# A change to a kernel

A Trainium2 kernel in raw Bass. Each change is traced through the code before it is run; then its result is given, and at the end why.

## The inputs

From the reference program:

~~~python
D_MODEL = 1024
BATCH = 1
SEQ = 256
DEPTH = 2
SC_WIDTH = D_MODEL // 2
SC_KERNEL = 3
MLA_HEADS = 8
MLA_NOPE = 64
MLA_ROPE = 32
MLA_V = 64
MLA_Q_RANK = 384
MLA_KV_RANK = 256
ROPE_BASE = 10000.0
Q_BLOCK = 128
IN_COLS = 3 * SC_WIDTH + MLA_Q_RANK + MLA_KV_RANK + MLA_ROPE
MIX_WIDTH = SC_WIDTH + MLA_HEADS * MLA_V
CONF_KERNEL = 31
CONF_WIDTH = D_MODEL
D_FF = 4 * D_MODEL
N_EVEN = (DEPTH + 1) // 2
N_ODD = DEPTH // 2
EPS = 1e-6
DEPTH_2 = 1
HEAD_DIM = 64
ROPE_THETA = 10000.0
NORM_EPS = 1e-6
NEG_INF = -1e30
DIFF_HEADS = 4
DIFF_V_DIM = 2 * HEAD_DIM
DIFF_WIDTH = DIFF_HEADS * DIFF_V_DIM
NSA_HEADS = 8
NSA_KV_GROUPS = 2
NSA_HEADS_PER_GROUP = NSA_HEADS // NSA_KV_GROUPS
NSA_WIDTH = NSA_HEADS * HEAD_DIM
KV_COLS = NSA_KV_GROUPS * HEAD_DIM
CMP_BLOCK = 32
CMP_STRIDE = 16
CMP_HIDDEN = 4 * HEAD_DIM
SLC_BLOCK = 64
SLC_TOPK = 16
WINDOW = 512
NSA_Q_BLOCK = 64
N_BRANCHES = 3
MIX_WIDTH_2 = DIFF_WIDTH + NSA_WIDTH
_drawn_inputs = setup_inputs
def setup_inputs(seed=0):
    out = dict(first_inputs(seed))
    for name, value in second_inputs(seed + 1).items():
        if name != "x":
            out[name + "_2"] = value
    return out
def setup_inputs(seed=0):
    import zlib
    import numpy as np
    out = dict(_drawn_inputs(seed))
    spreads = {}
    factors = {'even_q_norm': 8.0,
     'even_kv_norm': 7.534,
     'odd_b_pw1': 3.904,
     'odd_ln_b': 4.138,
     'lambda_q1_2': 200.0,
     'lambda_q2_2': 8.0,
     'lambda_k2_2': 8.0,
     'diff_subln_2': 3.244,
     'k_cmp_pos_2': 64.0,
     'v_cmp_pos_2': 4.585,
     'ffn_post_norm_2': 3.014,
     'lambda_k1_2': 8.0,
     'k_cmp_w1_2': 5.223,
     'k_cmp_w2_2': 5.025}
    for name, (base, spread) in spreads.items():
        noise = np.random.default_rng([zlib.crc32(name.encode()), seed]).standard_normal(out[name].shape)
        drawn = base * np.exp(spread * noise) if base else spread * noise
        out[name] = jnp.asarray(drawn.astype(out[name].dtype))
    for name, factor in factors.items():
        out[name] = (out[name] * factor).astype(out[name].dtype)
    return out
~~~

## The kernel

This version passes the check below. Parts that the changes do not touch are left out, as marked.

~~~python
from contextlib import ExitStack
import numpy as np
import concourse.bass as bass
from concourse import mybir
F32 = mybir.dt.float32
F32R = mybir.dt.float32r
BF16 = mybir.dt.bfloat16
I32 = mybir.dt.int32
ALU = mybir.AluOpType
ACT = mybir.ActivationFunctionType
AX = mybir.AxisListType.X
ds = bass.ds
P = 128
T = 256
M = T // P
D = 1024
KD = D // P
# ... lines 18 to 32 left out
HD = 64
DH = 4
# ... lines 35 to 37 left out
PIECE = 2048
RING = 4
# ... lines 40 to 83 left out
    both = np.arange(FFT) < FFT - 2
    for i, (first, end) in enumerate(SPANS):
        at = tokens[i] - (first - CONV_PAD)
        inside = (at >= 0) & (at < FFT)
        c[:, C_FWD + i * P:C_FWD + (i + 1) * P] = np.where(inside[:, None], wave(is_sin, at), 0.0)
        at = tokens[i] - first
# ... lines 90 to 104 left out
FIRST = {}
_n = 0
for _name, _count in STAGES:
    FIRST[_name] = _n
    _n += _count
W_IN_WIDE = (FIRST["w_in_gate"], FIRST["w_in_conv"], FIRST["w_in_conv"] + 2)
# ... lines 111 to 114 left out
        self.eng, self.sem, self.count, self.turn, self.per = eng, sem, 0, None, 0
    def link(self, ins):
        self.count += 1
        ins.then_inc(self.sem, 1)
        self.eng.wait_ge(self.sem, self.count if self.turn is None else self.turn * self.per + self.count)
    def enter(self, turn, per):
        self.turn, self.per, self.at = turn, per, self.count
# ... lines 122 to 124 left out
        self.turn = None
def two_blocks(nc, a, out):
    with ExitStack() as ctx:
# ... lines 128 to 130 left out
        def S(name):
            if name not in sems:
                sems[name] = ctx.enter_context(nc.semaphore(name))
            return sems[name]
        raw = [sb(f"raw{i}", [P, PIECE]) for i in range(RING)]
        w_hi = [sb(f"w_hi{i}", [P, PIECE], F32R) for i in range(RING)]
        w_lo = [sb(f"w_lo{i}", [P, PIECE], F32R) for i in range(RING)]
        x = sb("x_res", [P, M, D])
        act_hl = sb("act_hl", [P, KD, 2 * T], F32R)
        hl2 = sb("hl2", [P, 5, 2 * T], F32R)
        nrm = sb("nrm", [P, M, D])
        gain = [sb(f"gain{i}", [P, D]) for i in range(4)]
# ... lines 143 to 161 left out
        gsum, usum = AR(2048, 2, T), AR(2560, 2, T)
        esum = AR(3072, 2, T)
# ... lines 164 to 199 left out
        kT2 = AR(6144, 2, 2, T)
        dv = AR(8192, M, 512)
# ... lines 202 to 205 left out
        def kcv_at(h, a_):
            return 512 * (1 - h) + 256 * a_
        vsel = nrm[:, 1, 0:512].rearrange("p (h d) -> p h d", h=8)
# ... lines 209 to 211 left out
        hidrep = nrm[:, 0, 256:512].rearrange("p (c h n) -> p c h n", c=2, h=8)
        hid_kv = nrm[:, 0, 512:632]
        hidc, hidv = (hid_kv[:, 60 * i:60 * i + 60].rearrange("p (c n) -> p c n", c=2) for i in range(2))
        hid_th = nrm[:, 0, 640:760]
        hpre = nrm[:, 1, 512:768]
        kcT = nrm[:, 0, 896:926]
        w2k = sb("w2k", [P, 2, 2, HD])
        w2v = sb("w2v", [P, 2, HD])
# ... lines 220 to 235 left out
        mix_factor, half_factor = st[:, 190:192], st[:, 110:112]
        ff_factor, factor_row = st[:, 188:190], AR(3584, T)
# ... lines 238 to 253 left out
        Z_GROUPS = ((0, 1), (1, 1), (2, 2), (4, 2), (6, 2))
# ... lines 255 to 265 left out
            return col[:, 0, VC[name] + i:VC[name] + i + n]
# ... lines 267 to 272 stand in the diff
        def tall_out(bank, m, width=1024):
# ... lines 274 to 285 left out
        FIRST_STEPS = ((0, 0, 2), (0, 2, 2), (1, 0, 4), (0, 4, 4), (1, 4, 2), (1, 6, 2))
# ... lines 287 to 304 left out
        w_in_2, w_out_2 = view_k(a["w_in_2"][0]), view_k(a["w_out_2"][0])
# ... lines 306 to 324 left out
                    pw1[:, 4 * h:4 * h + 4, g, 256 * b:256 * b + 256] for g in range(2)])
# ... lines 326 to 332 stand in the diff
                piece[FIRST["cmp"] + 2 * a_ + h] = (8, 256, [cmp1[a_][:, 8 * h:8 * h + 8, :]])
# ... lines 334 to 353 left out
        with nc.Block() as block:
            @block.sync
            def _(sp):
                def load(n):
                    k, w, srcs = piece[n]
                    if FIRST["w_out_2"] <= n < FIRST["w_out_2"] + 4:
                        sp.wait_ge(S("pe_piece"), n - back(n) + 1)
# ... lines 361 to 363 left out
                    for i, src in enumerate(srcs):
                        part = w // len(srcs)
# ... lines 366 to 485 left out
            def _(gp):
                me = Steps(gp, S("pool_step"))
                cursor = [0]
                def hi(n):
                    gp.wait_ge(S(f"landed{slot_of(n)}"), landed_at(n))
                    if n >= back(n):
                        gp.wait_ge(S("pe_piece"), n - back(n) + 1)
                    w = width_of(n)
                    gp.tensor_scalar(w_hi[slot_of(n)][:, 0:w], raw[slot_of(n)][:, 0:w], 1.0, 0.0,
                                     ALU.mult, ALU.add).then_inc(S("w_hi"), 1)
                def hi_until(n):
                    while cursor[0] <= min(n, N_PIECES - 1):
                        hi(cursor[0])
                        cursor[0] += 1
# ... lines 500 to 537 left out
                def gains_product(at, g):
                    for q in (g, g + 1):
                        gp.wait_ge(S(f"gain{q % 4}"), 16 * (q // 4 + 1))
                    gp.tensor_tensor(both_gains[at], gain[g % 4][:, :], gain[(g + 1) % 4][:, :], ALU.mult)\
                        .then_inc(S("both_gains"), 1)
# ... lines 543 to 555 left out
                        gp.tensor_scalar(half_factor, mix_factor, 0.5, None, ALU.mult).then_inc(S("mix_factor"), 1)
# ... lines 557 to 591 left out
                for i, (gate, row) in enumerate(((gate_b, first_row), (gate_c, first_row_2))):
# ... lines 593 to 600 stand in the diff
                        gp.memset(rawb, 0.0).then_inc(S("bias_zero"), 1)
# ... lines 602 to 630 left out
                for par in range(2):
                    ins = gp.tensor_tensor(gate_one[:, par], one.unsqueeze(1).to_broadcast([P, 4, 2, 15]),
# ... lines 633 to 647 stand in the diff
                for par in range(2):
# ... lines 649 to 669 left out
                with gp.Fori(1, FF_BLOCKS - 2) as i:
                    for j in range(3):
# ... lines 672 to 675 left out
                        gp.wait_ge(S("pe_piece"), i * 3 + (q - FF_RING + 1))
# ... lines 677 to 684 left out
            def _(dve):
# ... lines 686 to 694 left out
                def lo_until(n):
                    while cursor[0] <= min(n, N_PIECES - 1):
                        lo(cursor[0])
                        cursor[0] += pieces_at(cursor[0])
# ... lines 699 to 710 left out
                def piece_done(n, turn=0, per=0):
                    dve.wait_ge(S("pe_piece"), turn * per + n + 1)
# ... lines 713 to 900 left out
                for i, quarter in enumerate((0.25, 0.0)):
# ... lines 902 to 909 left out
                    tsc(red, red, -3.1415925, None, ALU.max).then_inc(S("angles"), 1)
# ... lines 911 to 921 left out
                link(tsc(subln, subln, 1.0 - LAM_INIT, None, ALU.mult))
                link(dve.tensor_copy(mask_id[:, :], ident))
# ... lines 924 to 930 stand in the diff
                    stt(lat[:, m, 0:QR], ps[:, ACC + 2 * m, 0:QR], rs4[:, m:m + 1], bc[:, 0:QR], ALU.mult, ALU.mult)
                    stt(lat[:, m, QR:QR + KVR], ps[:, ACC + 2 * m + 1, 0:KVR], rs4[:, 2 + m:3 + m],
# ... lines 933 to 935 left out
                for m in range(M):
                    next_rstd()
# ... lines 938 to 944 stand in the diff
                    tt(hl2[:, k:k + n, T:2 * T], turned(ACC, k, n), hl2[:, k:k + n, 0:T].bitcast(F32),
# ... lines 946 to 949 left out
                dve.wait_ge(S("wide_read"), 6)
# ... lines 951 to 1147 left out
                dve.wait_ge(S("mix_factor"), 1)
# ... lines 1149 to 1161 left out
                tsc(gates[:, :, :], gates[:, :, :], 1.0, 0.5, ALU.add, ALU.mult).then_inc(S("gates"), 1)
# ... lines 1163 to 1173 left out
                rope_heads(tall_out(UP, 1), 1, 16, dqk[:, 1])
# ... lines 1175 to 1181 stand in the diff
                    link(tt(nqt[m][:, :, 2, :], ta[:, :, 0, :], tb[:, :, 0, :], ALU.add))
# ... lines 1183 to 1189 stand in the diff
                            hidv[:, c, :].rearrange("p (g n) -> p g n", g=2).unsqueeze(2).to_broadcast([P, 2, 4, 15]))
                    ins.then_inc(S("hidc"), 1)
                HEADS = DH + NH
                pcv = nrm[:, 0, 0:256].rearrange("p (r n) -> p r n", n=16)[:, :, 0:15]
                def row_max(u):
                    b, bank = u % 2, score_bank(u)
                    dve.wait_ge(S("att_scores"), u + 1)
                    if u >= 2:
                        dve.wait_ge(S("att_exp"), u - 1)
                    dve.tensor_reduce(nmx[b][:, 0:2], ps[:, bank:bank + 2, 0:128], AX, ALU.max, negate=True)
                    dve.tensor_reduce(nmx[b][:, 2:4], ps[:, bank:bank + 2, 128:384], AX, ALU.max, negate=True)\
                        .then_inc(S("att_max"), 1)
                def weigh(u):
                    b = u % 2
                    dve.wait_ge(S("att_exp"), u + 1)
# ... lines 1205 to 1213 left out
                    else:
# ... lines 1215 to 1218 left out
                        for m, c in enumerate((slice(0, 128), slice(128, 384))):
                            for a_ in range(2):
                                ins = tsc(p2[b][:, a_, c], p2[b][:, a_, c], cf[b][:, 2 * m + a_:2 * m + a_ + 1], None,
                                          ALU.mult)
# ... lines 1223 to 1230 stand in the diff
                    dve.wait_ge(S("cscores"), 1)
# ... lines 1232 to 1239 left out
                    tt(pcv, pcv, cmx.unsqueeze(2).to_broadcast([P, 16, 15]), ALU.subtract).then_inc(S("cshift"), 1)
                def compressed_weigh():
                    dve.wait_ge(S("cexp"), 1)
                    link(dve.tensor_reduce(crs, pcv, AX, ALU.add))
                    dve.reciprocal(crs, crs).then_inc(S("crs"), 1)
# ... lines 1245 to 1270 stand in the diff
                row_max(DH + 4)
                weigh(DH + 3)
# ... lines 1273 to 1280 left out
                for j in range(2):
                    his[0] += 1
                    dve.wait_ge(S("act_hi"), his[0])
                    stt(act_hl[:, 2 * j:2 * j + 2, T:2 * T], turned(ACC + 2, 2 * j, 2), subln,
                        act_hl[:, 2 * j:2 * j + 2, 0:T].bitcast(F32), ALU.mult, ALU.subtract).then_inc(S("act_lo"), 1)
# ... lines 1286 to 1288 left out
                lo_until(n + 19)
# ... lines 1290 to 1305 stand in the diff
                def ff_lo(i, dst=hl2):
                    dve.wait_ge(S("ff_hi"), i + 1)
# ... lines 1308 to 1315 stand in the diff
                    me.enter(i, 1)
# ... lines 1317 to 1333 left out
            def _(act):
# ... lines 1335 to 1343 left out
                def piece_done(n, turn=0, per=0):
                    act.wait_ge(S("pe_piece"), turn * per + n + 1)
# ... lines 1346 to 1348 left out
                def hi(n):
                    act.wait_ge(S(f"landed{slot_of(n)}"), landed_at(n))
                    if n >= back(n):
                        act.wait_ge(S("pe_piece"), n - back(n) + 1)
                    act.wait_ge(S("w_hi"), n)
                    w = width_of(n)
                    f(w_hi[slot_of(n)][:, 0:w], raw[slot_of(n)][:, 0:w], ACT.Copy).then_inc(S("w_hi"), pieces_at(n))
# ... lines 1356 to 1426 left out
                def first_high(i):
                    m, k0, n = FIRST_STEPS[i]
# ... lines 1429 to 1432 left out
                def second_piece_half(j):
# ... lines 1434 to 1436 left out
                    f(w_hi[1][:, c], raw[1][:, c], ACT.Copy).then_inc(S("w_hi" if j else "front_hi"), 1)
# ... lines 1438 to 1443 left out
                hi(2)
                hi(3)
# ... lines 1446 to 1453 stand in the diff
                            .then_inc(S("half_copied"), 1)
# ... lines 1455 to 1467 left out
                for c0, c1, i in ((0, QR, 0), (QR, QR + KVR, 2)):
                    for m in range(M):
                        f(lat[:, m, c0:c1], ps[:, ACC + 2 * m + i // 2, 0:c1 - c0], ACT.Square,
                          scale=1.0 / (c1 - c0) ** 0.5, accum_out=ss4[:, i + m:i + m + 1]).then_inc(S("lat_ssq"), 1)
                spread = ps[:, ACC:ACC + 4, :].rearrange("p (m b) n -> p m b n", m=2)[:, :, 1, 320:320 + P]
                f(first_row, spread, ACT.Copy)
                f(first_row_2, spread, ACT.Square).then_inc(S("first_rows"), 1)
# ... lines 1475 to 1477 left out
                for i, (k, n) in enumerate(((0, 2), (2, 2), (4, 1))):
                    act.wait_ge(S("lat_turned"), i + 1)
                    f(hl2[:, k:k + n, 0:T], turned(ACC, k, n), ACT.Copy).then_inc(S("lat_hi"), 1)
# ... lines 1481 to 1499 left out
                def pair_out(h, sem, bank, k0):
                    act.wait_ge(S(sem), h + 1)
                    act_high(ps[:, bank, 0:T].unsqueeze(1), k0, 1)
# ... lines 1503 to 1633 left out
                act.wait_ge(S("mix_factor"), 1)
                act.wait_ge(S("roped"), 1)
                for m in range(M):
                    src = tall_out(ACC, m)[:, 0:792]
                    scale = mix_factor[:, m:m + 1]
                    f(vsw[:, m, :, :], src[:, 256:768].rearrange("p (a v n) -> p a v n", a=2, v=2)[:, :, 1, :], ACT.Copy,
                      scale=scale)
# ... lines 1641 to 1647 left out
                for j in range(2):
                    act.wait_ge(S("kd_turned"), j + 1)
                    f(kT2[:, j, :, :], ps[:, ACC + j, :].rearrange("p (g t) -> p g t", g=2), ACT.Copy)\
                        .then_inc(S("kT2"), 1)
                act.wait_ge(S("kd_turned"), 4)
                for par in range(2):
                    ins = f(kcv[64 * par:64 * par + 64, :, :], turned_windows(par), ACT.Copy)
# ... lines 1655 to 1670 stand in the diff
                        f((nqT, nqT_swap)[swap][:, 2 * j:2 * j + 2, :], ps[:, ACC + 2 + j, :].rearrange("p (h t) -> p h t", h=2), ACT.Copy,
                          scale=HD ** -0.5).then_inc(S("nqT"), 1)
                def diff_out(u):
                    act.wait_ge(S("att_out"), u + 1)
                    scale = [rinv[u % 4][:, 2 * m:2 * m + 1] for m in range(M)]
                    for m in range(M):
                        f(od[:, 2 * u + m, :], ps[:, UP + 3, m * P:(m + 1) * P], ACT.Copy, scale=scale[m])
                    for m in range(M):
                        ins = f(od_junk[:, m, :], ps[:, UP + 3, m * P:(m + 1) * P], ACT.Square, scale=scale[m],
                                accum_out=ss8[:, 2 * u + m:2 * u + m + 1])
                    ins.then_inc(S("od"), 1)
                HEADS = DH + NH
                def exponentials(u):
                    b, bank = u % 2, score_bank(u)
                    act.wait_ge(S("att_max"), u + 1)
                    if u >= 2:
                        act.wait_ge(S("att_turned"), u - 1)
                    for m, c in enumerate((slice(0, 128), slice(128, 384))):
                        for j in range(2):
                            k = 2 * m + j
                            ins = f(p2[b][:, j, c], ps[:, bank + j, c], ACT.Exp, bias=nmx[b][:, k:k + 1],
                                    accum_out=rsum[b][:, k:k + 1])
                    ins.then_inc(S("att_exp"), 1)
                def probs_turned(u):
                    act.wait_ge(S("att_turned"), u + 1)
                    if u >= DH + 4:
                        act.wait_ge(S("att_out"), DH + (u - DH) // 2 - 1)
                    elif 2 <= u < DH + 2:
                        act.wait_ge(S("att_out"), u - 1)
                    if u < DH:
                        f(pt2[u % 2][:, 0, :], ps[:, UP + 2, 0:384], ACT.Copy).then_inc(S("att_pT"), 1)
# ... lines 1702 to 1724 stand in the diff
                probs_turned(DH)
                exponentials(DH + 2)
# ... lines 1727 to 1738 left out
                for j in range(2):
                    turns[0] += 1
# ... lines 1741 to 1752 stand in the diff
                    for j in range(2):
                        if j == 0:
                            act.wait_ge(S("front_out"), 2 * MLP_BLOCKS + i + 1)
                        else:
# ... lines 1757 to 1767 stand in the diff
                    act.wait_ge(S("ff_hidden"), i + 1)
                    f(dst[:, 0:2, 0:T], hb[:, 0:2, :], ACT.Copy, scale=0.5).then_inc(S("ff_hi"), 1)
# ... lines 1770 to 1784 left out
            def _(pe):
                def mm(o, l, r, start, stop):
                    return pe.matmul(o, l, r, start=start, stop=stop, skip_group_check=True)
                def turn(o, src):
                    return pe.transpose(o, src, ident[0:src.shape[0], 0:src.shape[0]])
                def keep_warm(bank, n):
                    for _ in range(n):
                        mm(ps[:, bank, :], mask_id[:, :], mask_neg[:, :].unsqueeze(1).to_broadcast([P, 4, P]), True, True)
                def arrived(n, turn_=0, per=0):
# ... lines 1794 to 1800 stand in the diff
                    for c0 in range(0, cols // P, 2):
                        if read:
                            pe.wait_ge(S(read[0]), read[1 + c0 // 2])
                        for part in range(2):
                            if c0 == 0:
                                pe.wait_ge(S("w_hi" if part == 0 else "w_split"), turn_ * per + n + 1)
                            for c in (c0, c0 + 1):
                                s = slice(c * P, (c + 1) * P)
                                for kk in range(k):
                                    act_k = moving[:, lhs_k0 + kk, :]
                                    if part == 0:
                                        mm(ps[:, bank + c, 0:width], wh[:, kk, s], act_k, first and kk == 0, False)
                                    else:
# ... lines 1814 to 1820 stand in the diff
                        pe.wait_ge(S("w_hi"), n + 1)
                    else:
                        arrived(n, turn_, per)
                    wh = w_hi[slot_of(n)][:, 0:k * cols].rearrange("p (k n) -> p k n", k=k)
                    wl = w_lo[slot_of(n)][:, 0:k * cols].rearrange("p (k n) -> p k n", k=k)
                    for parts in ((0, 2), (1,)) if low_last else ((0, 1, 2),):
                        if parts == (1,):
                            arrived(n, turn_, per)
                        for kk in range(k):
                            if k_waits:
                                need_lows(k_waits[kk])
                            for m in tiles:
                                h = lhs[:, lhs_k0 + kk, m * P:(m + 1) * P]
                                l = lhs[:, lhs_k0 + kk, T + m * P:T + (m + 1) * P]
                                for part in parts:
                                    lt, w = ((h, wh), (h, wl), (l, wh))[part]
# ... lines 1837 to 1842 left out
                    if free:
                        ins.then_inc(S("pe_piece"), 1)
                    return ins
                def tall_by_tile(n, lhs, first=False, waits=None, turn_bank=None):
# ... lines 1847 to 1960 left out
                turn(ps[:, UP + 2, 0:KD], gain_rows).then_inc(S("gain_turned"), 1)
# ... lines 1962 to 1978 left out
                for j, (k, kn) in enumerate(TALL_K):
                    tall(FIRST["w_in_tall"] + j, ACC, act_hl, k, j == 0, j == 2, kn, A_COLS, split=QR)
                    if j == 1:
                        pe.wait_ge(S("rstd"), 2)
                        for m in range(M):
                            mm(ps[:, ACC + 2 * m + 1, 320:320 + P], rs_pre[:, m:m + 1].to_broadcast([P, P]), ident,
                               False, True)
# ... lines 1986 to 1992 stand in the diff
                            for kk in range(k, k + kn):
# ... lines 1994 to 2002 left out
                pe.wait_ge(S("wide_read"), 6)
# ... lines 2004 to 2084 left out
                def mlp(n0, s):
# ... lines 2086 to 2088 left out
                    def up(n, i, per, turn_=None):
# ... lines 2090 to 2096 stand in the diff
                    up(n0 + 2, 0, 0)
# ... lines 2098 to 2116 left out
                def pw_part(n, h, m, bank, parts, by_lows=False, first=False):
                    wh, wl = pv_hl(w_hi, n), pv_hl(w_lo, n)
                    for kk in range(4):
# ... lines 2120 to 2123 left out
                        for lt, w in [((high, wh), (low, wh), (high, wl))[i] for i in parts]:
                            ins = mm(ps[:, bank, :], lt, w[:, kk, :], first, h == 1 and kk == 3)
                            first = False
# ... lines 2127 to 2226 left out
                for m in range(M):
# ... lines 2228 to 2233 left out
                    for j in range(4):
# ... lines 2235 to 2239 left out
                        if m == 1 and j < 2:
                            narrow(j, 1, True).then_inc(S("pe_piece"), 1)
                lows[0] += TILE_LOWS
                for j in range(2, 4):
                    arrived(n + j)
                    narrow(j, 0, True)
                    narrow(j, 1, True).then_inc(S("pe_piece"), 1)
                kd = tok2.rearrange("p (m a n) -> p m a n", m=2, a=8)
                for q in range(4):
                    if q == 3:
                        pe.wait_ge(S("roped"), 1)
                        pe.wait_ge(S("gate_e"), 1)
                        for j, kind in enumerate((1, 2, 0, 3)):
                            for g in range(2):
                                for m in range(M):
# ... lines 2255 to 2263 stand in the diff
                    for m in range(M):
# ... lines 2265 to 2291 stand in the diff
                    ins.then_inc(S("hid_turned"), 1)
                def turn_queries(swap):
                    pe.wait_ge(S("nq_roped"), 2)
                    for h in range(4):
                        if swap and h % 2 == 0:
                            pe.wait_ge(S("nqT"), h // 2 + 1)
                        for m in range(M):
                            ins = turn(ps[:, ACC + 2 + h // 2, (h % 2) * T + m * P:(h % 2) * T + (m + 1) * P],
                                       nqt[m][:, h].rearrange("p b d -> p (b d)")[:, HD * swap:HD * swap + P])
                        if h % 2:
                            ins.then_inc(S("nq_turned"), 1)
# ... lines 2303 to 2315 left out
                def scores_of(u):
# ... lines 2317 to 2319 left out
                    elif u < DH:
# ... lines 2321 to 2329 stand in the diff
                        pairs = [(dqkT[64 * j:64 * j + 64, u, :], dqkT[64 * j:64 * j + 64, 4 + u, :]) for j in range(2)]
# ... lines 2331 to 2336 left out
                def turn_of(u):
                    pe.wait_ge(S("att_probs"), u + 1)
                    if u < DH:
                        pe.wait_ge(S("dqkT"), 4)
                        if u:
                            pe.wait_ge(S("att_pT"), u)
                        ins = turn_probs(UP + 2, p2[u % 2][:, 0, :])
                    else:
                        if u == DH:
                            pe.wait_ge(S("cscores_read"), 1)
                        else:
                            pe.wait_ge(S("att_pT"), u)
                        for j in range(2):
                            ins = turn_probs(4 + j, p2[u % 2][:, j, :])
                    ins.then_inc(S("att_turned"), 1)
                def out_of(u):
# ... lines 2353 to 2358 stand in the diff
                    mm(o[:, 128:256], pt[:, 128:256], dv[:, 0, u * P:(u + 1) * P], True, False)
                    ins = mm(o[:, 128:256], pt[:, 256:384], dv[:, 1, u * P:(u + 1) * P], False, True)
                    ins.then_inc(S("att_out"), 1)
                def out_of_pair(p):
# ... lines 2363 to 2377 left out
                    ins.then_inc(S("att_out"), 1)
                def compressed_kv():
# ... lines 2380 to 2389 stand in the diff
                    pe.wait_ge(S("kcT"), 1)
                    pe.wait_ge(S("vsel"), 1)
                    pe.wait_ge(S("att_exp"), DH)
# ... lines 2393 to 2399 left out
                def turn_compressed():
                    pe.wait_ge(S("pcm"), 1)
                    pe.wait_ge(S("od"), DH)
# ... lines 2403 to 2428 stand in the diff
                out_of(3)
# ... lines 2430 to 2443 left out
                pe.wait_ge(S("att_exp"), DH + 7)
# ... lines 2445 to 2456 left out
                tall_by_tile(FIRST["w_out_2"] + 1, [(act_hl, 2), (act_hl, 4), (act_hl, 6)],
                             waits=[None, None, ("act_lo", lows[0])], turn_bank=TURN_BANK[5])
                f0 = FIRST["ffn"]
                def gate_up(n, i, per):
# ... lines 2461 to 2467 stand in the diff
                pe.wait_ge(S("factor_row"), 1)
# ... lines 2469 to 2485 left out
                ninth(1, 1).then_inc(S("pe_piece"), 1)
                tenth(1, 1).then_inc(S("pe_piece"), 1)
# ... lines 2488 to 2501 left out
~~~

## The check

Each version is built for the chip and then run in the instruction-level simulator with its race detector on. The run must end, and the outputs must be finite and agree with the reference within bounds. A version can fail by a data race, a semaphore race, a deadlock, NaN or inf, wrong values, a read of memory that it has not written, or a refusal by the build. The simulator fills memory that was never written with NaN and refuses most reads of bytes that still belong to an earlier tile.

## Change 1, to the kernel above

~~~diff
--- before.py
+++ after.py
@@ -267,6 +267,8 @@
         ps = ctx.enter_context(nc.psum_tensor("ps", [P, 8, 512], F32))
         ACC, UP = 0, 4
         TURN_BANK = (ACC, ACC, ACC, ACC, UP, ACC)
+        cmp_ps, hid_ps = ps[:, ACC, 0:256], ps[:, ACC + 3, 0:120]
+        kc_ps, vc_ps = ps[:, ACC + 3, 128:158], ps[:, ACC + 3, 192:256]
         PW_BANKS = ((4, 5), (1, 3), (4, 5), (4, 5))
         SPEC = 6
         FILTER = (SPEC, ACC)
@@ -326,7 +328,7 @@
         W2C = [(2048, 792), (0, 1024), (1024, 1024)]
         for c, (n0, n) in enumerate(W2C):
             for j in range(4):
-                k0, kn, c0, cn = (4 * (j % 2), 4, n0 + 512 * (j // 2), 512) if c == 2 else (2 * j, 2, n0, n)
+                k0, kn, c0, cn = (4 * (j % 2), 4, n0 + 512 * (1 - j // 2), 512) if c == 2 else (2 * j, 2, n0, n)
                 piece[FIRST["w_in_2"] + 4 * c + j] = (kn, cn, [w_in_2[:, k0:k0 + kn, c0:c0 + cn]])
         for a_ in range(2):
             for h in range(2):
@@ -593,8 +595,7 @@
                     gp.wait_ge(S("wide_read"), 2 * i + 2)
                     factor = row.rearrange("p m t -> p (m t)").unsqueeze(1).to_broadcast([P, 4, T])
                     gp.tensor_tensor(gate, gate, factor, ALU.mult).then_inc(S("gate_scaled"), 1)
-                    if i == 0:
-                        gains_product(0, 1)
+                gains_product(0, 1)
                 def mlp(n0, s):
                     hi_until(n0 + 3)
                     if s == 0:
@@ -633,15 +634,16 @@
                                            gv[:, par, :, :, 0].unsqueeze(3).to_broadcast([P, 4, 2, 15]), ALU.mult)
                 me.link(ins)
                 gp.wait_ge(S("kcv_raw"), 1)
+                gp.wait_ge(S("nq_roped"), 2)
                 for h in range(2):
                     pos = pos_cols[:, :, 8 * h:8 * h + 8].unsqueeze(2).to_broadcast([P, 2, 32, 8])
                     ins = gp.tensor_tensor(
-                        gain[3][:, kcv_at(h, 0):kcv_at(h, 2)].rearrange("p (a r e) -> p a r e", a=2, e=8),
+                        nrm[:, 0, kcv_at(h, 0):kcv_at(h, 2)].rearrange("p (a r e) -> p a r e", a=2, e=8),
                         kcv.rearrange("p a (r e) -> p a r e", e=8), pos, ALU.add)
                 ins.then_inc(S("kcv"), 1)
                 cursor[0] = FIRST["w_out_2"]
                 gp.wait_ge(S("w_hi"), cursor[0])
-                hi_until(FIRST["w_out_2"] + 1)
+                hi_until(FIRST["w_out_2"])
                 gp.wait_ge(S("cscores_read"), 1)
                 me.link(gp.memset(pcm, 0.0))
                 gp.wait_ge(S("cexp"), 1)
@@ -924,7 +926,7 @@
                 dve.tensor_copy(mask_neg[:, :], causal).then_inc(S("mask"), 1)
                 link(dve.memset(cx[:, :, 0:1], 0.0))
                 link(dve.memset(cx[:, :, T + 1:T + 2], 0.0))
-                lo_until(FIRST["w_in_conv"] + 1)
+                lo_until(FIRST["w_in_conv"] + 2)
                 dve.wait_ge(S("first_rows"), 1)
                 dve.wait_ge(S("lat_rstd"), 1)
                 for m in range(M):
@@ -938,7 +940,6 @@
                     ins = tsc(kf[:, m, :, NOPE:QKD], rt2[:, m, :].unsqueeze(1).to_broadcast([P, NH, ROPE]),
                               rs_pre[:, m:m + 1], None, ALU.mult)
                 ins.then_inc(S("kpe"), 1)
-                lo_until(FIRST["w_in_conv"] + 2)
                 wide_sum(1, gate_c)
                 for i, (k, n) in enumerate(((0, 2), (2, 2), (4, 1))):
                     dve.wait_ge(S("lat_hi"), i + 1)
@@ -1175,7 +1176,7 @@
                 dve.sem_inc(S("roped"), 1)
                 lo_until(n + 11)
                 def rope_queries_2(m):
-                    piece_done(n + 11)
+                    piece_done(n + 9)
                     src = ps[:, ACC + 2 + m, :].rearrange("p (a b d) -> p a b d", a=4, b=2)
                     ta, tb = (t[:, 0:512].rearrange("p (a b d) -> p a b d", a=4, b=2) for t in (t1, t2))
                     link(rope(nqt[m][:, :, 0:2, :], src, tab(C_COS, m, 4, 2), tab(C_SIN, m, 4, 2), ta, tb, HD // 2))
@@ -1183,7 +1184,7 @@
                     dve.sem_inc(S("nq_roped"), 1)
                 def compressed_hidden():
                     dve.wait_ge(S("hid_tanh"), 1)
-                    link(stt(hid_kv, hid_th, 1.0, ps[:, ACC + 1, 0:120], ALU.add, ALU.mult))
+                    link(stt(hid_kv, hid_th, 1.0, hid_ps, ALU.add, ALU.mult))
                     for c in range(2):
                         ins = dve.tensor_copy(
                             hidrep[:, c].rearrange("p (g r) n -> p g r n", g=2)[:, :, :, 0:15],
@@ -1223,8 +1224,8 @@
                     ins.then_inc(S("att_probs"), 1)
                 def compressed_kv():
                     dve.wait_ge(S("cmp_kv"), 1)
-                    tsc(kcT, ps[:, ACC + 1, 128:158], 0.5, None, ALU.mult).then_inc(S("kcT"), 1)
-                    stt(vsel, ps[:, ACC + 1, 192:256].unsqueeze(1).to_broadcast([P, 8, 64]), 0.5,
+                    tsc(kcT, kc_ps, 0.5, None, ALU.mult).then_inc(S("kcT"), 1)
+                    stt(vsel, vc_ps.unsqueeze(1).to_broadcast([P, 8, 64]), 0.5,
                         cst[:, C_BLK:C_BLK + 8].unsqueeze(2).to_broadcast([P, 8, 64]), ALU.mult, ALU.mult)\
                         .then_inc(S("vsel"), 1)
                 def compressed_shift():
@@ -1245,26 +1246,23 @@
                 def pair_low_2(p):
                     his[0] += 1
                     act_lo(ps[:, 6 + p % 2, 0:T].unsqueeze(1), 4 + p, 1, his[0])
-                row_max(0)
-                weigh(0)
                 rope_queries_2(0)
-                row_max(1)
                 rope_queries_2(1)
-                row_max(2)
-                weigh(1)
-                weigh(2)
-                compressed_hidden()
+                for u in range(3):
+                    row_max(u)
+                    weigh(u)
                 row_max(3)
-                compressed_kv()
                 row_max(DH)
                 weigh(3)
+                weigh(DH)
+                compressed_hidden()
                 row_max(DH + 1)
-                weigh(DH)
+                compressed_kv()
+                weigh(DH + 1)
                 compressed_shift()
                 row_max(DH + 2)
-                weigh(DH + 1)
+                compressed_weigh()
                 row_max(DH + 3)
-                compressed_weigh()
                 weigh(DH + 2)
                 dve.wait_ge(S("pcm_turned"), 1)
                 dve.tensor_copy(pcT, ps[:, UP + 3, 0:256]).then_inc(S("pcT"), 1)
@@ -1290,16 +1288,21 @@
                 pair_low_2(3)
                 boundary_later(5, FIRST["ffn"] - 1)
                 f0 = FIRST["ffn"]
-                def silu_gate(i):
+                def tanh_argument(i):
+                    dve.wait_ge(S("ff_sum"), 2 * i + 1)
+                    tt(esum, gsum, factor_row.unsqueeze(1).to_broadcast([P, 2, T]), ALU.mult)\
+                        .then_inc(S("ff_arg"), 1)
+                def silu_gate(i, first=False):
                     for j in range(2):
                         dve.wait_ge(S("ff_half"), 2 * i + j + 1)
                         dst = (gsum, usum)[j]
                         tt(dst, ps[:, UP + 2 * j:UP + 2 * j + 2, 0:T], htmp[:, 2 * j:2 * j + 2, :], ALU.add)\
                             .then_inc(S("ff_sum"), 1)
-                        if j == 0:
-                            dve.wait_ge(S("ff_sum"), 2 * i + 1)
-                            tt(esum, gsum, factor_row.unsqueeze(1).to_broadcast([P, 2, T]), ALU.mult)\
-                                .then_inc(S("ff_arg"), 1)
+                        if j == 0 and not first:
+                            tanh_argument(i)
+                    if first:
+                        dve.wait_ge(S("factor_row"), 1)
+                        tanh_argument(i)
                     dve.wait_ge(S("ff_tanh"), i + 1)
                     link(stt(gsum, esum, 1.0, gsum, ALU.add, ALU.mult))
                     tt(hb[:, 0:2, :], gsum, usum, ALU.mult).then_inc(S("ff_hidden"), 1)
@@ -1308,8 +1311,7 @@
                     stt(dst[:, 0:2, T:2 * T], hb[:, 0:2, :], 0.5, dst[:, 0:2, 0:T].bitcast(F32), ALU.mult, ALU.subtract)\
                         .then_inc(S("ff_lo"), 1)
                 lo_until(f0 + 2)
-                dve.wait_ge(S("factor_row"), 1)
-                silu_gate(0)
+                silu_gate(0, first=True)
                 lo_until(f0 + 3)
                 ff_lo(0)
                 with dve.Fori(0, FF_BLOCKS - 2) as i:
@@ -1446,8 +1448,11 @@
                 for m in range(M):
                     first_square(m)
                 def wide_half(b):
-                    piece_done(W_IN_WIDE[b] + 1)
                     for j in range(2):
+                        if b == 1 and j == 0:
+                            act.wait_ge(S("front_wide"), 1)
+                        else:
+                            piece_done(W_IN_WIDE[b] + 1)
                         if b:
                             act.wait_ge(S("wide_read"), 2 * b - 1 + j)
                         f(ctmp[:, 2 * j:2 * j + 2, :], ps[:, UP + 2 * j:UP + 2 * j + 2, T:2 * T], ACT.Copy)\
@@ -1655,16 +1660,13 @@
                 ins.then_inc(S("kcv_raw"), 1)
                 for k in range(10, 12):
                     hi(n + k)
-                piece_done(n + 9)
-                for m in range(M):
-                    f(dv[:, m, :], ps[:, ACC + m, :], ACT.Copy, scale=mix_factor[:, m:m + 1]).then_inc(S("dv"), 1)
                 for j in range(4):
                     act.wait_ge(S("dqk_turned"), j + 1)
                     f(dqkT[:, 2 * j:2 * j + 2, :], ps[:, UP + j, :].rearrange("p (h t) -> p h t", h=2), ACT.Copy,
                       scale=HD ** -0.5 if j < 2 else 1.0).then_inc(S("dqkT"), 1)
                 def hidden_out():
                     piece_done(FIRST["cmp"] + 3)
-                    f(hpre, ps[:, ACC, 0:256], ACT.Copy).then_inc(S("hpre"), 1)
+                    f(hpre, cmp_ps, ACT.Copy).then_inc(S("hpre"), 1)
                 def queries_turned(swap):
                     for j in range(2):
                         act.wait_ge(S("nq_turned"), 2 * swap + j + 1)
@@ -1702,23 +1704,26 @@
                     else:
                         f(pt2[(u - DH) % 4], ps[:, 4:6, 0:384], ACT.Copy).then_inc(S("att_pT"), 1)
                 exponentials(0)
+                queries_turned(0)
                 exponentials(1)
                 probs_turned(0)
-                hidden_out()
-                queries_turned(0)
+                queries_turned(1)
                 exponentials(2)
+                piece_done(n + 11)
+                for m in range(M):
+                    f(dv[:, m, :], ps[:, ACC + m, :], ACT.Copy, scale=mix_factor[:, m:m + 1]).then_inc(S("dv"), 1)
                 probs_turned(1)
-                diff_out(0)
-                act.wait_ge(S("hid_turned"), 1)
-                f(hid_th, ps[:, ACC + 1, 0:120], ACT.Tanh, scale=0.5).then_inc(S("hid_tanh"), 1)
-                queries_turned(1)
-                diff_out(1)
                 exponentials(3)
                 probs_turned(2)
+                diff_out(0)
                 exponentials(DH)
+                hidden_out()
+                probs_turned(3)
+                act.wait_ge(S("hid_turned"), 1)
+                f(hid_th, hid_ps, ACT.Tanh, scale=0.5).then_inc(S("hid_tanh"), 1)
+                diff_out(1)
+                exponentials(DH + 1)
                 diff_out(2)
-                exponentials(DH + 1)
-                probs_turned(3)
                 act.wait_ge(S("cshift"), 1)
                 pcv = nrm[:, 0, 0:256].rearrange("p (r n) -> p r n", n=16)[:, :, 0:15]
                 f(pcv, pcv, ACT.Exp).then_inc(S("cexp"), 1)
@@ -1741,12 +1746,13 @@
                     act.wait_ge(S("turned"), turns[0])
                     act_high(turned(ACC + 2, 2 * j, 2), 2 * j, 2, subln)
                 probs_turned(DH + 6)
-                hi(n + 18)
+                hi(n + 17)
                 pair_out(DH + 1, "att_out", 7, 5)
                 probs_turned(DH + 7)
                 pair_out(DH + 2, "att_out", 6, 6)
+                hi(n + 18)
+                pair_out(DH + 3, "att_out", 7, 7)
                 hi(n + 19)
-                pair_out(DH + 3, "att_out", 7, 7)
                 boundary_later(5, FIRST["ffn"] - 1)
                 f0 = FIRST["ffn"]
                 def gate_half(i, turn):
@@ -1757,11 +1763,11 @@
                             piece_done(f0 + 1 if turn is None else f0 + 3, 0 if turn is None else turn, 3)
                         if turn is not None:
                             act.wait_ge(S("ff_sum"), 2 * i - 1 + j)
-                        elif j == 1:
-                            act.wait_ge(S("spread"), 1)
-                            f(factor_row, ps[:, ACC, 0:T], ACT.Copy).then_inc(S("factor_row"), 1)
                         f(htmp[:, 2 * j:2 * j + 2, :], ps[:, UP + 2 * j:UP + 2 * j + 2, T:2 * T], ACT.Copy)\
                             .then_inc(S("ff_half"), 1)
+                    if turn is None:
+                        act.wait_ge(S("spread"), 1)
+                        f(factor_row, ps[:, ACC, 0:T], ACT.Copy).then_inc(S("factor_row"), 1)
                     act.wait_ge(S("ff_arg"), i + 1)
                     f(esum, esum, ACT.Tanh, scale=0.5).then_inc(S("ff_tanh"), 1)
                 def ff_hi(i, dst=hl2):
@@ -1794,7 +1800,7 @@
                     pe.wait_ge(S("w_split"), turn_ * per + n + 1)
                 def pv_hl(tile, n):
                     return tile[slot_of(n)][:, :].rearrange("p (k n) -> p k n", k=4)
-                def wide(n, bank, lhs_k0, moving, first, last, k, cols, turn_=0, per=0, read=None, out=False):
+                def wide(n, bank, lhs_k0, moving, first, last, k, cols, turn_=0, per=0, read=None, out=None):
                     wh = w_hi[slot_of(n)][:, 0:k * cols].rearrange("p (k n) -> p k n", k=k)
                     wl = w_lo[slot_of(n)][:, 0:k * cols].rearrange("p (k n) -> p k n", k=k)
                     width = moving.shape[2]
@@ -1814,7 +1820,7 @@
                                         ins = mm(ps[:, bank + c, 0:width // 2], wl[:, kk, s], act_k[:, 0:width // 2],
                                                  False, last and kk == k - 1)
                         if out and c0 == 0:
-                            ins.then_inc(S("front_out"), 1)
+                            ins.then_inc(S(out), 1)
                     ins.then_inc(S("pe_piece"), 1)
                 def tall(n, bank, lhs, lhs_k0, first, last, k, cols, turn_=0, per=0, tiles=range(M), free=True, half=None, apart=2, split=512, low_last=False, k_waits=None):
                     if low_last:
@@ -1986,7 +1992,8 @@
                 for b in (1, 2):
                     for h in range(2):
                         wide(W_IN_WIDE[b] + h, UP, 4 * h, act_hl, h == 0, h == 1, 4, 512,
-                             read=("wide_read", 2 * b - 1, 2 * b) if h == 0 else None)
+                             read=("wide_read", 2 * b - 1, 2 * b) if h == 0 else None,
+                             out="front_wide" if b == 1 and h == 1 else None)
                     if b == 1:
                         pe.wait_ge(S("kpe"), 1)
                         for i, (k, kn) in enumerate(((0, 2), (2, 2), (4, 1))):
@@ -2090,7 +2097,7 @@
                         free = ("up_read", 2 * blocks + 2 * i + 1, 2 * blocks + 2 * i + 2)
                         for h in range(2):
                             wide(n + h, UP, 4 * h, act_hl, h == 0, h == 1, 4, 512, i if turn_ is None else turn_, per,
-                                 read=free if h == 0 else None, out=h == 1)
+                                 read=free if h == 0 else None, out="front_out" if h == 1 else None)
                     def down(n, i, per, first):
                         for h in range(2):
                             tall(n + h, ACC, hl2, 2 * h, first and h == 0, False, 2, 1024, i, per)
@@ -2255,9 +2262,9 @@
                                     ins = turn(ps[:, ACC + j, g * T + m * P:g * T + (m + 1) * P], kd[:, m, 2 * kind + g, :])
                             ins.then_inc(S("kd_turned"), 1)
                     tall(n + 4 + q, UP, act_hl, 2 * q, q == 0, q == 3, 2, 1024, low_last=q == 0)
-                pe.wait_ge(S("kT2"), 2)
+                pe.wait_ge(S("kcv_raw"), 1)
                 for h in range(2):
-                    tall(n + 8 + h, ACC, act_hl, 4 * h, h == 0, h == 1, 4, 512, apart=1)
+                    tall(n + 8 + h, ACC + 2, act_hl, 4 * h, h == 0, h == 1, 4, 512, apart=1)
                 pe.wait_ge(S("roped"), 2)
                 tk = tok2.rearrange("p (m h d) -> p m h d", m=2, h=8)
                 for h in range(8):
@@ -2265,27 +2272,39 @@
                         ins = turn(ps[:, UP + h // 2, (h % 2) * T + m * P:(h % 2) * T + (m + 1) * P], tk[:, m, h, :])
                     if h % 2:
                         ins.then_inc(S("dqk_turned"), 1)
-                def query_block(h):
-                    if h == 0:
-                        pe.wait_ge(S("kcv_raw"), 1)
-                    tall(FIRST["w_in_2"] + 10 + h, ACC + 2, act_hl, 4 * h, h == 0, h == 1, 4, 512, apart=1)
+                def value_part(i):
+                    q, k0 = FIRST["w_in_2"] + 10 + i // 2, 2 * (i % 2)
+                    if i == 0:
+                        pe.wait_ge(S("kT2"), 2)
+                    if k0 == 0:
+                        arrived(q)
+                    wh, wl = pv_hl(w_hi, q), pv_hl(w_lo, q)
+                    for kk in (k0, k0 + 1):
+                        k = 4 * (i // 2) + kk
+                        for m in range(M):
+                            h = act_hl[:, k, m * P:(m + 1) * P]
+                            l = act_hl[:, k, T + m * P:T + (m + 1) * P]
+                            for part, (lt, w) in enumerate(((h, wh), (h, wl), (l, wh))):
+                                ins = mm(ps[:, ACC + m, :], lt, w[:, kk, :], k == 0 and part == 0, k == KD - 1 and part == 2)
+                    if k0:
+                        ins.then_inc(S("pe_piece"), 1)
                 def compress():
                     n = FIRST["cmp"]
                     pe.wait_ge(S("kcv"), 1)
-                    pe.wait_ge(S("dv"), 1)
+                    pe.wait_ge(S("dv"), 2)
                     for q in range(4):
                         pe.wait_ge(S(f"landed{slot_of(n + q)}"), landed_at(n + q))
                     for kk in range(8):
                         for q in range(4):
                             a_, h = q // 2, q % 2
                             at = kcv_at(h, a_) + 8 * h + kk
-                            ins = mm(ps[32 * q:32 * q + 32, ACC, 0:256], gain[3][:, at:at + 249:8],
+                            ins = mm(cmp_ps[32 * q:32 * q + 32, :], nrm[:, 0, at:at + 249:8],
                                      pv(raw, n + q)[:, kk, :], kk == 0, kk == 7)
                     ins.then_inc(S("pe_piece"), 4)
                 def turn_hidden():
                     pe.wait_ge(S("hpre"), 1)
-                    pe.wait_ge(S("dv"), 2)
-                    turned_hid = ps[:, ACC + 1, 0:120].rearrange("p (a c n) -> p c a n", a=2, c=2)
+                    pe.wait_ge(S("att_exp"), DH + 1)
+                    turned_hid = hid_ps.rearrange("p (a c n) -> p c a n", a=2, c=2)
                     for c in range(2):
                         ins = mm(turned_hid[:, c], hpre[:, c * P:(c + 1) * P],
                                  cst[:, C_WIN:C_WIN + 60].rearrange("p (a n) -> p a n", a=2), True, True)
@@ -2321,9 +2340,8 @@
                         pe.wait_ge(S("att_exp"), u)
                     elif u == DH:
                         pe.wait_ge(S("nqT"), 4)
+                    elif u == DH + 1:
                         pe.wait_ge(S("hpre"), 1)
-                    elif u == DH + 1:
-                        pe.wait_ge(S("vsel"), 1)
                     else:
                         pe.wait_ge(S("att_exp"), u - 1)
                     if u < DH:
@@ -2353,6 +2371,8 @@
                     pe.wait_ge(S("att_pT"), u + 1)
                     if u:
                         pe.wait_ge(S("od"), u)
+                    else:
+                        pe.wait_ge(S("dv"), 2)
                     pt = pt2[u % 2][:, 0, :]
                     o = ps[:, UP + 3, :]
                     mm(o[:, 0:128], pt[:, 0:128], dv[:, 0, u * P:(u + 1) * P], True, True)
@@ -2380,10 +2400,10 @@
                     pe.wait_ge(S("hidc"), 1)
                     pe.wait_ge(S("small"), 16 * 12)
                     for c in range(2):
-                        mm(ps[:, ACC + 1, 128:158], w2k[:, c, :, :].rearrange("p u d -> p (u d)"), hidc[:, c, :],
+                        mm(kc_ps, w2k[:, c, :, :].rearrange("p u d -> p (u d)"), hidc[:, c, :],
                            c == 0, c == 1)
                     for c in range(2):
-                        ins = mm(ps[:, ACC + 1, 192:256], hidrep[:, c].rearrange("p h n -> p (h n)"), w2v[:, c, :],
+                        ins = mm(vc_ps, hidrep[:, c].rearrange("p h n -> p (h n)"), w2v[:, c, :],
                                  c == 0, c == 1)
                     ins.then_inc(S("cmp_kv"), 1)
                 def compressed_scores():
@@ -2403,26 +2423,28 @@
                     for m in range(M):
                         ins = turn(ps[:, UP + 3, m * P:(m + 1) * P], pcm[:, m].rearrange("p h n -> p (h n)"))
                     ins.then_inc(S("pcm_turned"), 1)
-                query_block(0)
+                value_part(0)
                 scores_of(0)
-                query_block(1)
+                value_part(1)
+                turn_queries(0)
                 scores_of(1)
+                value_part(2)
                 turn_of(0)
-                compress()
+                turn_queries(1)
                 scores_of(2)
-                turn_queries(0)
+                value_part(3)
                 turn_of(1)
-                turn_queries(1)
-                out_of(0)
-                turn_hidden()
                 scores_of(3)
-                out_of(1)
-                compressed_kv()
                 scores_of(DH)
                 turn_of(2)
+                out_of(0)
+                compress()
+                out_of(1)
+                turn_of(3)
+                turn_hidden()
                 scores_of(DH + 1)
+                compressed_kv()
                 out_of(2)
-                turn_of(3)
                 compressed_scores()
                 scores_of(DH + 2)
                 turn_of(DH)
@@ -2461,7 +2483,7 @@
                     free = ("ff_sum", 2 * i + 1, 2 * i + 2)
                     for h in range(2):
                         wide(n + h, UP, 4 * h, act_hl, h == 0, h == 1, 4, 512, i, per,
-                             read=free if h == 0 else None, out=h == 1)
+                             read=free if h == 0 else None, out="front_out" if h == 1 else None)
                 wide_by_tile(f0, ACC, out=True)
                 spread_factor()
                 gate_up(f0 + 2, 0, 0)
~~~

### Trace

1. Hunks in order.
 - PSUM names: `cmp_ps` is bank 0; `hid_ps`, `kc_ps`, `vc_ps` are bank 3, formerly bank 1.
 - W2C: the column halves of pieces n+8..n+11 are swapped.
 - Pool: `gains_product(0, 1)` moves behind both gate scalings. The kcv sum goes to `nrm[:, 0]` instead of `gain[3]`, after `nq_roped` 2. Pool stops at `w_out_2`.
 - DVE: `lo_until(w_in_conv + 2)` moves earlier, `rope_queries_2` waits for n+9, and the attention order and `silu_gate(first)` change.
 - ACT: `wide_half` waits on `front_wide`, dv moves later, the attention order changes, `hi(n+17)` is added and `factor_row` moves.
 - PE: `out` becomes a semaphore name, queries go to banks 2 and 3 by `tall`, `value_part` is new in banks 0 and 1, and waits and order change.

2. Weights. For c == 2, j = 0,1 gives c0 = 1024 + 512 = 1536 and j = 2,3 gives 1024. Pieces n+8, n+9 were values and are now queries; n+10, n+11 are values. `tall(n + 8 + h, ACC + 2, ...)` puts queries where `rope_queries_2` reads (`ACC + 2 + m`). `value_part` writes `ACC + m`, which the dv copy reads. Data and consumers match.

3. `value_part` by hand. i=0: q=n+10, k=0,1; i=1: k=2,3, then `pe_piece`; i=2: q=n+11, k=4,5; i=3: k=6,7, then `pe_piece`. Start occurs only at k=0, part 0, once per bank; stop at k=7, part 2. All three hi/lo products are present. `compress` then adds 4, so the count stays in piece order. Matmuls complete in order by the Trainium skill's TensorE page, so the last increment covers the piece.

4. Do the new bank users overwrite unread data? Banks 0 and 1 held the kT2 turns: `pe.wait_ge(S("kT2"), 2)` at i=0 closes that. Banks 2 and 3 held the windows: `kcv_raw` is waited for before the tall. `turn_queries(0)` overwrites banks 2 and 3 after `nq_roped` 2, after both ropes. `turn_queries(1)` waits `nqT` 1 and 2. `cmp_ps` in bank 0 waits `dv` 2.

5. Bank 3 for the hidden turn. `score_bank` is left out. Old `scores_of(DH + 1)` waited for `vsel`, the reader of bank 1, and DH waited for `nqT` 4, the reader of banks 2 and 3. That fits DH on 2 and 3, DH+1 on 0 and 1. Then `turn_hidden` waits `att_exp` DH+1, so the DH scores are read. `scores_of(DH + 1)` waits `hpre`, so `cmp_ps` is read, and dv was read before compress. `scores_of(DH + 2)` returns to banks 2 and 3 behind `compressed_scores`, which waits `kcT` and `vsel`. Closed under that inference.

6. Deadlock walk with DH=4.
 - Ropes run after n+9; PE value 0, S0, value 1, turn 0. S1 needs `att_exp` 1, from E0, from row_max(0). T0 needs weigh(0). Turn 1 needs nqT 1,2, from ACT after E0. S2 needs E1. T1 needs P0, which follows E1 and T0.
 - S3 needs E2, behind `queries_turned(1)`, whose turns are issued. S4 needs nqT 4. T2 needs P1, which follows dv, which needs piece n+11, already issued as value 3.
 - O0 needs pT 1 and dv. Compress needs kcv from Pool after `nq_roped`, and dv 2. O1 needs od 1: ACT E3, P2 (needs T2 and att_out 1), D0. All are issued.
 - T3 needs weigh(3), behind row_max(DH), whose scores exist. `turn_hidden` needs hpre after E(DH), whose `att_turned` 3 is T2.
 - P3 needs T3 and `att_out` 2 from O1. Tanh needs hid_turned. `compressed_hidden` gives hidc, then PE `compressed_kv`, then the DVE one.
 - O2 needs od 2 from D1. E(DH+1) needs row_max(DH+1), placed before DVE `compressed_kv`. D2 needs O2. The exponent needs `cshift`, behind weigh(DH+1), which needs E(DH+1). `compressed_weigh` needs `cexp` only. T(DH) needs `cscores_read`. No cycle appears.

7. `nrm[:, 0]` as kcv target. `kcv_at` gives h=0 columns 512:1024 and h=1 0:512. Largest read for h=0, a=1, kk=7: 775+248=1023. For h=1, a=1: 271+248=519. All are written. Later users: `hid_th` follows `hid_turned`, `hidrep` and `hid_kv` follow `hid_tanh`, `kcT` follows `cmp_kv`, and `pcv` follows the scores. Each lies behind compress through hpre. `hpre` and `vsel` are in row 1. Does another owner still hold row 0? The definitions of `t1`, `t2`, `nqt` and `tok2` are left out. The new `nq_roped` 2 wait covers rope scratch.

8. Earlier ropes. Waiting for n+9 lets DVE write nqt and scratch while PE may still turn `tok2`; formerly n+11 put it behind those turns. Whether nqt shares bytes with tok2 stands in left-out lines. No printed line shows an overlap.

9. Hi pieces. n+16 is `w_out_2`: Pool does it, giving `w_hi` n+17, and ACT `hi(n+17)` waits exactly that. Then n+18 and n+19 follow, one each and none missing. DVE `lo_until(n + 19)` needs ACT's `hi(n+19)`, now behind `pair_out(DH + 3)`. That needs the fourth pair's output, whereas `pair_low_2(3)` comes after the DVE line. The bank 7 predecessor is pair 1, whose low half has to be earlier; the lines between are left out. No printed cycle.

10. `front_wide`. At c0=0, with h=1, banks UP and UP+1 have their last product, and ACT j=0 reads just those two banks while PE continues in UP+2, UP+3. j=1 still waits for the piece. b=2 waits `wide_read` 3 and 4. The separate name leaves the `front_out` counts untouched. The `wide` calls in the printed hunks pass names or None; `wide_by_tile` has its own left-out body.

11. `lo_until(w_in_conv + 2)` earlier. The w_lo slot needs pieces up to w_in_conv-2, and their lows precede it on DVE. The old place was before `wide_sum(1)`, so its hi could not depend on that sum. The producer of that hi is left out, so nothing printed makes it wait on kpe.
 `gains_product` later has its `both_gains` increment preserved.

12. `silu_gate(0, first=True)`. ACT copies both halves without needing factor_row, then waits `spread`, copies, and increments `factor_row`. DVE sums both, waits `factor_row`, and forms esum. `ff_sum` reaches 2, PE's `gate_up` gets 1 and 2, and PE waits `factor_row` before reusing bank 0. `factor_row` at 3584 starts where `esum` (3072+512) ends. The tanh waits `ff_arg` 1. No cycle or overlap.

13. Weighing. Nothing printed fails. The riskiest new access is Pool's write of `nrm[:, 0]`, ordered by `gp.wait_ge(S("nq_roped"), 2)` before and by `pe.wait_ge(S("kcv"), 1)` after. Remaining doubt is a data race through left-out aliases in steps 7 and 8, then a cycle in left-out order in step 9. The forecast is a pass.

Verdict before the run: it passes the check (chance of passing: 72 in 100).

### Result

The version passed the check. It also gave the right result on a Trainium2 chip.

## Why change 1 passed

A near version failed with a data race:

~~~text
PsumBankConflict: PSUM bank conflict (core 0): Activation READ(ps) and the earlier PE WRITE(ps) both use PSUM bank 7, partitions 0-31, and nothing orders them: the earlier instruction is PE instruction #3302 and engine Activation is only synchronized with PE instructions through #3293.
Prior Instruction I-5761 :  PE Matmult out=[dt.float32@ps_set+3840:[[4096, 32], [1, 256]]] in=[dt.float32@raw0_set+512:[[2048, 128], [1, 256]], dt.float32@nrm_set+514:[[2048, 128], [8, 32]]] start_tensor_calc=False stop_tensor_calc=False tile_size=(128, 32) tile_position=(0, 0) 
[cut]
~~~

From that version to this one:

~~~diff
--- before.py
+++ after.py
@@ -268,6 +268,6 @@
         ACC, UP = 0, 4
         TURN_BANK = (ACC, ACC, ACC, ACC, UP, ACC)
-        cmp_ps, hid_ps = ps[:, UP + 3, 256:512], ps[:, UP + 2, 384:504]
-        kc_ps, vc_ps = ps[:, UP + 2, 384:414], ps[:, UP + 2, 416:480]
+        cmp_ps, hid_ps = ps[:, ACC, 0:256], ps[:, ACC + 3, 0:120]
+        kc_ps, vc_ps = ps[:, ACC + 3, 128:158], ps[:, ACC + 3, 192:256]
         PW_BANKS = ((4, 5), (1, 3), (4, 5), (4, 5))
         SPEC = 6
@@ -2292,4 +2292,5 @@
                     n = FIRST["cmp"]
                     pe.wait_ge(S("kcv"), 1)
+                    pe.wait_ge(S("dv"), 2)
                     for q in range(4):
                         pe.wait_ge(S(f"landed{slot_of(n + q)}"), landed_at(n + q))
@@ -2303,4 +2304,5 @@
                 def turn_hidden():
                     pe.wait_ge(S("hpre"), 1)
+                    pe.wait_ge(S("att_exp"), DH + 1)
                     turned_hid = hid_ps.rearrange("p (a c n) -> p c a n", a=2, c=2)
                     for c in range(2):
@@ -2340,5 +2342,5 @@
                         pe.wait_ge(S("nqT"), 4)
                     elif u == DH + 1:
-                        pe.wait_ge(S("dv"), 2)
+                        pe.wait_ge(S("hpre"), 1)
                     else:
                         pe.wait_ge(S("att_exp"), u - 1)
~~~

It holds because `compress()` keeps its PSUM output apart from the attention output. PE issues `out_of(0)`, `compress()`, `out_of(1)`. `out_of(0)` writes `ps[:, UP + 3, :]`, bank 7, and ACT's `diff_out(0)` reads that bank. Only `out_of(1)` waits for `S("od")`; `compress()` does not.

The near version put `cmp_ps` at `ps[:, UP + 3, 256:512]`. Its message gives a Matmult at `ps_set+3840`, which is 7*512+256, with an operand at `nrm_set+514`. That equals `kcv_at(0, 0) + 2`, so it is the kk=2, q=0 product of `compress()`. The ACT instruction is not named; likely it is a `diff_out(0)` copy. Disjoint columns do not help: the Trainium skill's PSUM page makes the rule one engine at a time per bank and quadrant, and the message reports the same.

Here `cmp_ps` is `ps[:, ACC, 0:256]`, bank 0. Its earlier reader is the `dv` copy, closed by `pe.wait_ge(S("dv"), 2)`. Its own reader is `hidden_out`. `pe.wait_ge(S("hpre"), 1)` at `u == DH + 1` holds back the next scores, which likely use banks 0 and 1 (`score_bank` is left out). The move needs both orders, which the `dv` wait in `out_of(0)` and the `hpre` wait in `turn_hidden()` already give just before.

The trace in hindsight. The forecast was right. Steps 4 and 5 decided it: bank 0 is entered behind `dv` 2 and left behind `hpre`, and bank 3 is entered behind `att_exp` DH+1. Step 13 called Pool's `nrm[:, 0]` write the riskiest access, while the near run failed on the bank of `cmp_ps`; no step compared that bank with `diff_out`'s bank 7. Step 5 rested on an inferred `score_bank`, step 7 on the guess that `nq_roped` covers rope scratch, and steps 8, 9 and 11 on left-out lines. The pass settles those doubts about aliases and cycles for the simulator's run; the chip run gave a right result too.

To carry over. When a matmul is placed between two uses of a PSUM bank that another engine reads, check its output's bank, not its columns, against that reader's semaphore, and check the waits on entering and leaving any new bank.
